# A change to a kernel

A Trainium2 kernel in Tile. Each change is traced through the code before it is run; then its result is given, and at the end why.

## The inputs

From the reference program:

~~~python
D_MODEL = 1024
BATCH = 1
SEQ = 512
DEPTH = 1
CHUNK = 64
CONV_CH = D_MODEL
CONV_WIDTH = 31
SG_WIDTH = D_MODEL
SG_HEADS = 8
SG_HEAD_DIM = SG_WIDTH // SG_HEADS
SG_BLOCK = 128
N_GROUPS = 4
EXPERTS_PER_GROUP = 8
N_EXPERTS = N_GROUPS * EXPERTS_PER_GROUP
TOP_K = 2
D_EXPERT = D_MODEL // 2
EXPERT_BLOCK = 256
IN_COLS = 2 * CONV_CH + 2 * SG_WIDTH + 2 * D_MODEL
EPS = 1e-6
DEPTH_2 = 2
N_META = 16
MIX_WIDTH = D_MODEL
ATTN_WIDTH = MIX_WIDTH // 2
CONV_WIDTH_2 = MIX_WIDTH - ATTN_WIDTH
HEAD_DIM = 64
N_Q_HEADS = ATTN_WIDTH // HEAD_DIM
N_KV_HEADS = 2
GROUP = N_Q_HEADS // N_KV_HEADS
KV_WIDTH = N_KV_HEADS * HEAD_DIM
CONV_GROUPS = 8
CONV_K = 3
WINDOW = 128
BLOCK = 128
LEAD_PAD = BLOCK - N_META
ROPE_THETA = 500000.0
ROT_DIM = HEAD_DIM // 4
D_FF = 4 * D_MODEL
IN_WIDTH = ATTN_WIDTH + 2 * KV_WIDTH + 3 * CONV_WIDTH_2
_drawn_inputs = setup_inputs
def setup_inputs(seed=0):
    out = dict(first_inputs(seed))
    for name, value in second_inputs(seed + 1).items():
        if name != "x":
            out[name + "_2"] = value
    return out
def setup_inputs(seed=0):
    import zlib
    import numpy as np
    out = dict(_drawn_inputs(seed))
    spreads = {}
    factors = {'sg_ln_g': 8.712,
     'b_sg': 18.482,
     'b_router_group': 50.854,
     'b_router_expert': 31.675,
     'sinks_2': 8.0,
     'conv_b': 3.312,
     'conv_ln_g': 5.864,
     'conv_ln_b': 6.898,
     'b_conv_out': 2.813,
     'sg_ln_b': 23.046,
     'b_sg_out': 3.339,
     'b_out': 3.79,
     'norm_ffn_g': 5.009}
    for name, (base, spread) in spreads.items():
        noise = np.random.default_rng([zlib.crc32(name.encode()), seed]).standard_normal(out[name].shape)
        drawn = base * np.exp(spread * noise) if base else spread * noise
        out[name] = __import__('jax').numpy.asarray(drawn.astype(out[name].dtype))
    for name, factor in factors.items():
        out[name] = (out[name] * factor).astype(out[name].dtype)
    return out
~~~

## The kernel

This version passes the check below. Parts that the changes do not touch are left out, as marked.

~~~python
from collections import deque
from contextlib import ExitStack
import numpy as np
import concourse.bacc as _bacc
import concourse.bass as bass
import concourse.tile as tile
from concourse import mybir
from concourse.bass import ds
from concourse.bass_utils import run_bass_kernel_spmd
F32 = mybir.dt.float32
F32R = mybir.dt.float32r
BF16 = mybir.dt.bfloat16
I32 = mybir.dt.int32
AF = mybir.ActivationFunctionType
ALU = mybir.AluOpType
AX = mybir.AxisListType
PSUM = bass.MemoryType.PSUM
D = 1024
KC = 8
T = 512
NT = 4
EPS = 1e-6
TAPS = 31
UNIT = 1024
NE = 32
NSTAT = 2
NHEAVY = 6
# ... lines 28 to 33 stand in the diff
        self.at, n = {}, 0
        for name, w in spec:
            self.at[name] = (n, w)
            n += w
        self.n = n
C1 = Cols([
    ("g_mix", 8), ("b_a1", 8), ("b_a2", 8), ("b_u", 8), ("b_ga", 8), ("b_gb", 8),
    ("conv_b", 8), ("cln_g", 8), ("cln_b", 8), ("b_co", 8), ("b_so", 8), ("b_out", 8),
    ("g_ffn", 8), ("g_fin", 8), ("g_sg", 8), ("conv_w", 8 * TAPS),
])
CS = Cols([
    ("ident", 128), ("tri", 128), ("ii", 64), ("eye32", 32), ("iota64", 64), ("iota128", 128), ("iota32", 32),
    ("g4", 4), ("e8", 8), ("sort", 32), ("cap", 32), ("off", 1), ("pid", 1), ("p64", 1),
])
C2 = Cols([("pre", 8), ("post", 8), ("mpre", 8), ("mpost", 8), ("ag", 4), ("cg", 4), ("cw", 12)])
class Stream:
    def __init__(self, nc, raw, parts, ahead):
        self.nc, self.raw, self.parts, self.ahead = nc, raw, parts, ahead
        self.todo, self.ready, self.split = deque(), deque(), 0
        self.late, self.lag = deque(), False
    def plan(self, *sources):
        self.todo.extend((s, True) for s in sources)
    def plan_raw(self, *sources):
        self.todo.extend((s, False) for s in sources)
    def _emit(self):
        nc = self.nc
        src, cut = self.todo.popleft()
        src = src() if callable(src) else src
        w = self.raw.tile([128, UNIT], F32, tag="raw", name="raw")
        nc.sync.dma_start(w, src)
        if not cut:
            self.ready.append((w, None))
            return
        hi = self.parts.tile([128, UNIT], F32R, tag="whi", name="whi")
        lo = self.parts.tile([128, UNIT], F32R, tag="wlo", name="wlo")
        nc.scalar.activation(hi, w, AF.Copy)
        self.late.append((lo, w, hi))
        if not self.lag:
            self.lower()
        self.ready.append((hi, lo))
        self.split += 1
    def lower(self):
        while self.late:
            lo, w, hi = self.late.popleft()
            self.nc.vector.tensor_tensor(lo, w, hi.bitcast(F32), op=ALU.subtract)
    def begin(self, n, parts):
        src, m = [self.todo.popleft()[0] for _ in range(n)], UNIT // parts
        w = [self.raw.tile([128, UNIT], F32, tag="raw", name="raw") for _ in range(n)]
        for _ in range(n):
            self.ready.append((self.parts.tile([128, UNIT], F32R, tag="whi", name="whi"),
                               self.parts.tile([128, UNIT], F32R, tag="wlo", name="wlo")))
            self.split += 1
        pieces = [(i, slice(j * m, j * m + m)) for j in range(parts) for i in range(n)]
        self.cuts = deque((w[i], self.ready[i], s) for i, s in pieces)
        return [lambda i=i, s=s: self.nc.sync.dma_start(w[i][:, s], src[i][:, s]) for i, s in pieces]
    def cut(self, n):
        for _ in range(n):
            w, (hi, lo), s = self.cuts.popleft()
            self.nc.scalar.activation(hi[:, s], w[:, s], AF.Copy)
            self.nc.vector.tensor_tensor(lo[:, s], w[:, s], hi[:, s].bitcast(F32), op=ALU.subtract)
    def get(self, ahead=None):
        self.prefetch(1 + (self.ahead if ahead is None else ahead))
        u = self.ready.popleft()
        if u[1] is not None:
            self.split -= 1
        return u
    def prefetch(self, n):
        while self.todo and (not self.ready or self.split < n and len(self.ready) - self.split < 6):
            self._emit()
class Kernel:
    def __init__(self, tc, a, dbg=None):
        self.tc, self.nc, self.a, self.dbg = tc, tc.nc, a, dbg or {}
        self.bg = deque()
    def run_bg(self, n):
        while n > 0 and self.bg:
            n -= self.bg.popleft()()
    def split(self, hi, lo, src):
        self.nc.scalar.activation(hi, src, AF.Copy)
        self.nc.vector.tensor_tensor(lo, src, hi.bitcast(F32), op=ALU.subtract)
    def mm3(self, out, whi, wlo, xhi, xlo, first, last):
# ... lines 114 to 117 left out
    def dense(self, ps, x, w=None, ks=range(KC)):
        hi, lo = w or self.ws.get()
# ... lines 120 to 172 left out
    def col(self, name, i):
        o, _ = C1.at[name]
        return self.c1[:, o + i:o + i + 1]
    TT = [(i * 128, 128) for i in range(NT)]
    def chunk(self, name, dt=F32):
        return self.ck.tile([128, T], dt, tag="ck", bufs=39, name=name)
    def bank(self, name, shape=(128, T)):
        return self.ps.tile(list(shape), F32, tag="bank", bufs=8, name=name)
    def block1(self, x1):
        nc, tc, a, ws = self.nc, self.tc, self.a, self.ws
        chunk, bank, col = self.chunk, self.bank, self.col
# ... lines 184 to 208 left out
        held = []
# ... lines 210 to 217 left out
        def later(steps, f):
            due.append([steps, f])
        def fetch(n):
            ws.lag = True
            ws.prefetch(n)
            ws.lag = False
            spend(1.13 * len(ws.late))
            later(LOWER, ws.lower)
        def products(ps, x, ahead=4):
            w = [ws.get(0) for _ in ps]
# ... lines 228 to 233 left out
        with ExitStack() as es:
            rp = es.enter_context(tc.tile_pool(name="rp1", bufs=1, side="right", reuse_waits="tile"))
            def tmp(name, dt=F32):
                return rp.tile([128, T], dt, tag="tmp", bufs=5, name=name)
            def small(name):
                return rp.tile([128, NT], F32, tag="small", bufs=4, name=name)
            act(rp.tile([128, 1], F32, name="soon"), self.eps, AF.Sqrt)
            self.warm(22)
            self.load_consts("c1", 0, 8)
            w = ws.begin(2, 2)
            loads = [lambda c=c: nc.sync.dma_start(x1[c], a["xT"][c]) for c in range(KC)]
# ... lines 245 to 249 left out
            for c in range(KC):
                if c in (0, 4):
                    ws.cut(1)
                hi, lo = chunk("gh", F32R), chunk("gl", F32R)
                act(hi, x1[c], AF.Copy, scale=col("g_mix", c))
                if c in (0, 4):
                    ws.cut(1)
                sq.append(tmp("sq"))
                act(sq[c], x1[c], AF.Square)
                stt(lo, x1[c], col("g_mix", c), hi.bitcast(F32), op0=ALU.mult, op1=ALU.subtract)
                xg.append((hi, lo))
                if c == KC - 1:
                    ws.prefetch(3)
# ... lines 263 to 265 left out
            rsb = chunk("rsb")
# ... lines 267 to 272 left out
            def rms_rows(diag):
# ... lines 274 to 276 left out
                act(rp.tile([128, 1], F32, name="early"), self.eps, AF.Sigmoid)
                bg.extend((1.3, lambda c=c: normed(c)) for c in range(KC))
                bg.append(first.pop())
            def normed(c):
                n, hl = tmp("xn"), (chunk("xnh", F32R), chunk("xnl", F32R))
                stt(n, x1[c], col("g_mix", c), rsb, op0=ALU.mult, op1=ALU.mult)
# ... lines 283 to 287 left out
            wst = rp.tile([128, 8, 128], F32, name="wst")
            rows = {}
            ones_r = rp.tile([2, 128], F32R, name="ones_r")
            act(ones_r, self.ones[:2], AF.Copy)
            ypad = TAPS - 1
            A, y = [None] * KC, x1
            def padded(name):
                return rp.tile([128, T + ypad], F32, tag="A", bufs=KC, name=name)
# ... lines 296 to 307 left out
            def sums():
                state["sums"] = 0
                for _ in done:
# ... lines 311 to 347 left out
            def cn_out(c):
                tt(y[c], y[c], state["r"], op=ALU.mult)
                act(y[c], y[c], AF.Silu, bias=col("cln_b", c), scale=col("cln_g", c))
                yn.append((chunk("yh", F32R), chunk("yl", F32R)))
# ... lines 352 to 370 left out
            for c in range(KC):
# ... lines 372 to 400 left out
                if c == 4:
                    for h in range(2):
                        def row(i, n=1):
                            return bass.AP(tensor=a["rows"].tensor, offset=a["rows"].offset + i * D + h * T, ap=[[0, n], [1, T]])
                        rows["v", h] = chunk("bv")[:2], chunk("bvh", F32R)[:2], chunk("bvl", F32R)[:2]
                        nc.gpsimd.dma_start(rows["v", h][0], row(0, 2))
                        for i in (1, 2):
                            rows[i, h] = chunk("sgr")[:2]
# ... lines 409 to 415 left out
            v = [[None] * 2 for _ in range(NT)]
            st = rp.tile([128, NT, 2, 6], F32, name="st")
            for h in range(2):
                pv = [bank("pv") for _ in range(NT)]
                for q in range(4):
                    hi, lo = ws.get(0)
# ... lines 422 to 434 left out
                for t in range(NT):
                    v[t][h] = chunk("v")
# ... lines 437 to 440 left out
            mv = rp.tile([128, NT, 2], F32, name="mv")
# ... lines 442 to 456 left out
            sgb = [chunk("sgb") for _ in range(2)]
# ... lines 458 to 464 left out
            for c in range(KC):
                p = bank("p")
                products([p], xn)
                uc = chunk("u")
# ... lines 469 to 483 left out
            def head(h):
# ... lines 485 to 493 left out
                s[h] = chunk("sh", F32R), chunk("sl", F32R)
                lag(*s[h], sv)
            mixb = []
            def gate_b(c):
                p = bank("p")
                products([p], xn)
                mixb.append(chunk("gb") if c < 6 else padded("gb")[:, :T])
# ... lines 501 to 518 left out
            for c in range(KC):
                p = bank("p")
                products([p], xn)
                ga.append(chunk("ga"))
# ... lines 523 to 527 left out
            def conv_out(c, p):
                stt(ga[c], p, col("b_co", c), ga[c], op0=ALU.add, op1=ALU.mult)
                tt(mixb[c], mixb[c], ga[c], op=ALU.add)
                mix.append((chunk("mh", F32R), chunk("ml", F32R)))
                self.split(*mix[c], mixb[c])
            p = [bank("p") for _ in range(3)]
# ... lines 534 to 540 left out
    def mixed(self, x1, mix, rp, rt):
        nc = self.nc
        wr = rp.tile([128, KC, 4 + NE], F32, name="wr")
        nc.sync.dma_start(wr, self.a["wr"])
        x = []
        for c in range(KC):
            x.append(self.chunk("x0"))
            nc.sync.dma_start(x[c], self.a["xT"][c])
        acc, hg = self.chunk("acc"), [None] * KC
        tok = rt.tile([128, NT, D], F32, name="tok")
        pl = [self.bank("pl") for _ in range(NT)]
# ... lines 552 to 559 left out
        early = [self.bank("p") for _ in range(2)]
        w = [self.ws.get(2 - i) for i in range(2)]
# ... lines 562 to 564 left out
        for c in range(KC):
# ... lines 566 to 570 left out
            nc.vector.scalar_tensor_tensor(x1[c], p, self.col("b_out", c), x[c], op0=ALU.add, op1=ALU.add)
            hg[c] = self.chunk("hg")
            nc.vector.tensor_scalar(hg[c], x1[c], self.col("g_ffn", c), None, op0=ALU.mult)
            if c == 0:
                nc.scalar.activation(acc, x1[c], AF.Square)
            else:
                sq = self.chunk("sq")
                nc.scalar.activation(sq, x1[c], AF.Square)
                nc.vector.tensor_tensor(acc, acc, sq, op=ALU.add)
                tokens(c - 1)
            if c == KC - 2:
                nc.scalar.activation(rp.tile([128, 1], F32, name="warm"), self.eps, AF.Sqrt)
        tokens(KC - 1)
        return acc, tok, pl
    def warm(self, n):
        p = self.bank("warm")
        for _ in range(n):
            self.nc.tensor.matmul(p.rearrange("p (a b) -> p a b", a=4), self.ones_b,
                                  self.ones_b[:, None, :].to_broadcast([128, 4, 128]), start=True, stop=True)
    def router(self, acc, tok, pl, rp):
        nc, a = self.nc, self.a
        V, tt = nc.vector, nc.vector.tensor_tensor
        def new(name, *shape, dt=F32, pool=None):
            return (pool or rp).tile([128] + list(shape), dt, name=name)
        def keep(name, *shape, dt=F32):
            return new(name, *shape, dt=dt, pool=self.cp)
        def first(name, vals, m, iota, n):
            e = new(name + "_e", NT, n)
            tt(e, vals, m[:, :, None].to_broadcast([128, NT, n]), op=ALU.is_equal)
            io = iota[:, None, :].to_broadcast([128, NT, n])
            tt(e, e, io, op=ALU.mult)
            i = new(name + "_i", NT)
            V.tensor_reduce(i, e, op=ALU.min, axis=AX.X)
            o = new(name + "_o", NT, n)
            tt(o, io, i[:, :, None].to_broadcast([128, NT, n]), op=ALU.is_equal)
            return o
        n = 4 + NE
        br = new("br", n)
        nc.sync.dma_start(br, bass.AP(tensor=a["br"].tensor, offset=a["br"].offset, ap=[[0, 128], [1, n]]))
        pr, r = self.bank("pr"), new("r", NT)
        self.rstd_cols(pr, r, self.TT, acc, self.mean[:, :1])
        L = new("L", NT, n)
        for t in range(NT):
            V.scalar_tensor_tensor(L[:, t], pl[t][:, :n], r[:, t:t + 1], br, op0=ALU.mult, op1=ALU.add)
        hh, hl = [[None] * 2 for _ in range(NT)], [[None] * 2 for _ in range(NT)]
        for h in range(2):
            for t in range(NT):
                hh[t][h] = self.chunk("hh", F32R)
                nc.scalar.activation(hh[t][h], tok[:, t, h * 512:h * 512 + 512], AF.Copy, scale=r[:, t:t + 1])
        self.hh, self.hl = hh, hl
        def lower(h):
            for t in range(NT):
                hl[t][h] = self.chunk("hl", F32R)
# ... lines 624 to 626 left out
        gm = new("gm", NT)
        V.tensor_reduce(gm, gl, op=ALU.max, axis=AX.X)
        gd = new("gd", NT, 4)
        tt(gd, gl, gm[:, :, None].to_broadcast([128, NT, 4]), op=ALU.subtract)
        og = first("g", gl, gm, self.cst("g4"), 4)
        m4 = new("m4", NT, 4, 8)
        tt(m4, el, og[:, :, :, None].to_broadcast([128, NT, 4, 8]), op=ALU.mult)
        e8 = new("e8", NT, 8)
        V.tensor_reduce(e8, m4.rearrange("p t g e -> p t e g"), op=ALU.add, axis=AX.X)
        v1, v2 = new("v1", NT), new("v2", NT)
# ... lines 637 to 641 left out
        A = []
        for i, o in enumerate((o1, o2)):
            A.append(new(f"A{i}", NT, 4, 8))
            tt(A[i], og[:, :, :, None].to_broadcast([128, NT, 4, 8]), o[:, :, None, :].to_broadcast([128, NT, 4, 8]),
               op=ALU.mult)
        A = [t.rearrange("p t g e -> p t (g e)") for t in A]
        As, Ab = new("As", NT, NE), new("Ab", NT, NE, dt=BF16)
# ... lines 649 to 660 left out
        cum, cnt = new("cum", NT, NE), new("cnt", NE)
# ... lines 662 to 666 left out
        tw, junk = new("tw", NT, NE), new("junk", NE)
        pos, perm = new("pos", NE), new("perm", 64)
        w = self.wts = [keep("w1", NT), keep("w2", NT)]
        gt = [self.chunk("gt") for _ in range(2)]
        def weights():
            ex = new("ex", NT)
# ... lines 673 to 677 left out
            gs = new("gs", NT)
# ... lines 679 to 685 left out
        def order():
            ck = new("ck", NE)
# ... lines 688 to 693 left out
            pc = new("pc", 1)
# ... lines 695 to 705 left out
        def rows():
# ... lines 707 to 709 left out
            rwT = self.chunk("rwT")
# ... lines 711 to 720 left out
        cc = new("cc", 1)
        def keys():
            kc = new("kc", NT, NE)
            pk_ = new("pkey", NE)
# ... lines 725 to 732 left out
            for i in range(2):
                kd.append(self.chunk("kd"))
                self.diag(kd[i], self.key[i], self.TT)
        def keys_rows(i):
            pb, kb = self.bank("pb"), self.chunk("keyb")
# ... lines 738 to 742 left out
        def overs():
            pn = self.bank("pn")
            nc.tensor.matmul(pn[:, :NE], cc[:NE].to_broadcast([NE, 128]), perm[:NE, :NE], start=True, stop=True)
            over, self.nov, self.oov = new("over", NE), keep("nov", NE), keep("oov", NE)
            tt(over, pn[:, :NE], self.cst("cap"), op=ALU.subtract)
            V.tensor_scalar(self.nov, over, 0.0, None, op0=ALU.is_gt)
            for i in range(1, 4):
                V.scalar_tensor_tensor(self.nov, over, float(128 * i), self.nov, op0=ALU.is_gt, op1=ALU.add)
# ... lines 751 to 771 left out
    def places():
# ... lines 773 to 775 left out
        while heavies or lights:
            if heavies and (n % 3 < 2 or len(lights) < 2):
                groups.append([heavies.pop(0)] + ([lights.pop(0)] if lights else []))
            else:
                groups.append([lights.pop(0) for _ in range(min(2, len(lights)))])
# ... lines 781 to 783 left out
    def steps(groups):
        out, due = [], None
        for g, blocks in enumerate(groups):
            for b, ps in enumerate(blocks):
# ... lines 788 to 791 left out
                due = ("down", g, b, 0)
        return out + [due]
    def expert_units(self):
        we, nc = self.a["we"], self.nc
        state = {}
        def src(p, j):
            def get():
                if p < NSTAT:
                    return we[p, j]
                if p not in state:
                    state[p] = nc.sync.value_load(self.eoi[0:1, p:p + 1], min_val=0, max_val=NE - 1)
                return we[ds(state[p], 1), j].rearrange("o p n -> (o p) n")
            return get
        groups = self.groups = self.places()
        for kind, g, b, q in self.steps(groups):
            if kind == "gu":
                self.ws.plan(*[src(groups[g][b][q], j) for j in range(8)])
            else:
                self.ws.plan_raw(*[src(p, 8 + j) for j in range(4) for p in groups[g][b]])
    def setup(self, g):
# ... lines 812 to 814 left out
        for i in range(2):
            pt = self.chunk("P", F32R)[:, :2 * nb * 128].rearrange("p (t n) -> p t n", t=2)
            for b, ps in enumerate(blocks):
                n = len(ps)
                m = 128 // n
                io = self.cst("iota128", m)
                self.nc.vector.tensor_tensor(
                    pt[:, :, b * 128:b * 128 + 128].rearrange("p t (q j) -> p t q j", q=n),
                    io[:, None, None, :].to_broadcast([128, 2, n, m]),
                    table[:, 2 * i:2 * i + 2, ps[0]:ps[0] + n, None].to_broadcast([128, 2, n, m]), op=ALU.is_equal)
            P += [pt[:, 0], pt[:, 1]]
        self.xg[g] = [[self.chunk("xg", F32R) for _ in range(4)] for _ in blocks]
        self.onehot[g] = P
    def gather(self, g, *cs):
        blocks, P = self.groups[g], self.onehot[g]
        n = 128 * len(blocks)
        pg = [self.bank("pg") for _ in cs]
        for s, src in enumerate((self.hh, self.hl)):
            for p, c in zip(pg, cs):
                for t in range(NT):
                    self.nc.tensor.matmul(p[:, s * n:s * n + n], src[t][c // 4][:, (c % 4) * 128:(c % 4) * 128 + 128],
                                          P[t], start=t == 0, stop=t == NT - 1)
        for p, c in zip(pg, cs):
            for b, ps in enumerate(blocks):
                q = len(ps)
                dst = self.xg[g][b][c // 2].rearrange("p (c q s j) -> p c q s j", c=2, q=q, s=2)[:, c % 2]
                view = p[:, :2 * n].rearrange("p (s b q j) -> p b q s j", s=2, b=len(blocks), q=q)[:, b]
                self.nc.scalar.activation(dst, view, AF.Copy)
    def experts(self, x1, rp, rest):
        nc, ws = self.nc, self.ws
        V, mm = nc.vector, nc.tensor.matmul
        groups, xg, onehot = self.groups, self.xg, self.onehot
        wsl, hs, made = {}, {}, {}
        def setup_weights(g):
            table = self.rwp if g else self.rw
            pw = self.bank("pw")
            for b, ps in enumerate(groups[g]):
                m = 128 // len(ps)
                for q, p in enumerate(ps):
                    for t in range(NT):
                        mm(pw[q * m:q * m + m, b:b + 1], onehot[g][t][:, b * 128 + q * m:b * 128 + q * m + m].bitcast(F32),
                           table[:, t, NE + p:NE + p + 1], start=t == 0, stop=t == NT - 1)
            wsl[g] = rp.tile([128, 2], F32, tag="wsl", bufs=4, name="wsl")
            V.tensor_copy(wsl[g][:, :len(groups[g])], pw[:, :len(groups[g])])
        def gu(g, b, q, fill):
            pg, pu = self.bank("gate"), self.bank("up")
            light = len(groups[g][b]) == 2
            for j in range(8):
                hi, lo = ws.get()
                po = (pg, pu)[j % 2]
                for kk in range(2):
                    c = 2 * (j // 2) + kk
                    xt, s = xg[g][b][c // 2], slice(kk * 512, kk * 512 + 512)
                    if light:
                        xh = xt[:, kk * 256 + q * 128:kk * 256 + q * 128 + 128]
                    else:
                        xh, xl = xt[:, kk * 256:kk * 256 + 128], xt[:, kk * 256 + 128:kk * 256 + 256]
                    mm(po, xh, hi[:, s], start=c == 0, stop=False)
                    mm(po, xh, lo[:, s], start=False, stop=c == KC - 1 and light)
                    if not light:
                        mm(po, xl, hi[:, s], start=False, stop=c == KC - 1)
                fill(j)
            gs, us = self.chunk("gs"), self.chunk("us")
            nc.scalar.activation(gs, pg, AF.Copy)
            V.tensor_copy(us, pu)
            return gs, us
        def hidden(g, b, q, gs, us):
            light = len(groups[g][b]) == 2
            m, eye = (64, self.cst("ii")) if light else (128, self.ident)
            if light:
                t = self.bank("gT")
                pt = [t[:, :256], t[:, 256:]]
            else:
                pt = [self.bank("gT"), self.bank("uT")]
            for src, dst in zip((gs, us), pt):
                for f in range(4):
                    mm(dst[:, f * m:(f + 1) * m], src[:, f * 128:(f + 1) * 128], eye, start=True, stop=True)
            h = hs[g, b, q] = self.chunk("hs")[:, :4 * m]
            nc.scalar.activation(h, pt[0], AF.Silu)
            V.tensor_tensor(h, h, pt[1], op=ALU.mult)
        def to_tokens(g, b):
            ps = groups[g][b]
            base = rp.tile([128, 1], F32, tag="base", bufs=2, name="base")
            V.tensor_scalar(base, self.cst("pid" if len(ps) == 1 else "p64"), float(ps[0] * KEY), None, op0=ALU.add)
            pt = self.chunk("PT", F32R)
# ... lines 900 to 912 stand in the diff
                        mm(py[i][q * m:q * m + m], hs[g, b, q][:, k * m:k * m + m], w[q][:, i * 512:i * 512 + 512],
                           start=k == 0, stop=k == 3)
                slot(n)
            ys, wc = [], wsl[g][:, b:b + 1]
            for h in range(2):
                yh = rp.tile([128, T], F32R, tag="y", bufs=12, name="yh")
                yl = rp.tile([128, T], F32R, tag="y", bufs=12, name="yl")
                nc.scalar.activation(yh, py[h], AF.Copy, scale=wc)
                V.scalar_tensor_tensor(yl, py[h], wc, yh.bitcast(F32), op0=ALU.mult, op1=ALU.subtract)
                ys.append((yh, yl))
            return ys, pt
        def combine(batch, c):
            pc = self.bank("pc")
            last = len(batch) - 1
            for n, (ys, pt) in enumerate(batch):
                yh, yl = ys[c // 4]
                s = slice((c % 4) * 128, (c % 4) * 128 + 128)
                mm(pc, yh[:, s], pt, start=n == 0, stop=False)
                mm(pc, yl[:, s], pt, start=False, stop=n == last)
            V.tensor_tensor(x1[c], x1[c], pc, op=ALU.add)
        class Spread:
            def __init__(self):
                self.pieces, self.left, self.credit = deque(), 1, 0.0
            def put(self, pieces, slots, wait):
                self.pieces.extend(pieces)
                self.left, self.credit, self.wait = slots, 0.0, wait
            def slot(self, n=1):
                if self.pieces:
                    self.left -= n
                    self.wait -= n
                    if self.wait < 0:
                        self.credit += n * len(self.pieces) / max(self.left + n, 1)
                        self.run(int(self.credit + 1e-6))
            def run(self, n):
                for _ in range(min(n, len(self.pieces))):
                    self.credit -= 1
                    self.pieces.popleft()()
        gathers, combines = Spread(), Spread()
        def slot(n=1):
            gathers.slot(n)
            combines.slot(n)
        def later(batch):
            if batch:
                combines.run(99)
                combines.put([lambda c=c: combine(batch, c) for c in range(KC)], 32, 4)
        rest = deque(rest)
        batch, prev = [], None
        steps = self.steps(groups)
        n_gu = 0
        for i, (kind, g, b, q) in enumerate(steps):
            if kind == "down":
                final = i == len(steps) - 1
                if final:
                    later(batch)
                    batch = []
# ... lines 968 to 979 stand in the diff
                if g + 1 < len(groups):
                    self.setup(g + 1)
                    ahead = sum(8 for s in steps[i:] if s[0] == "gu" and s[1] == g)
                    ahead += sum(4 * len(groups[s[1]][s[2]]) for s in steps[i:] if s[0] == "down" and s[1] < g)
                    ahead += sum(4 * len(ps) for ps in groups[g][:-1])
                    gathers.put([lambda g=g, c=c: self.gather(g + 1, c) for c in range(KC)]
                                + [lambda g=g: setup_weights(g + 1)], ahead - 1, 1)
                if n_gu == 1:
                    rest.appendleft(lambda: setup_weights(0))
            def fill(j):
                if j == 1 and prev:
                    hidden(*prev)
                if rest and (n_gu or j in (3, 5, 7)) and j > 1:
                    rest.popleft()()
                slot()
            prev = (g, b, q) + gu(g, b, q, fill)
            n_gu += 1
    def overflow(self, x1, rp):
        nc, tc = self.nc, self.tc
        V, mm = nc.vector, nc.tensor.matmul
        tt, ts, stt = V.tensor_tensor, V.tensor_scalar, V.scalar_tensor_tensor
        ctr = rp.tile([128, 1], F32, name="ctr")
        V.memset(ctr, 0.0)
        n = nc.values_load(self.ntot[0:1, 0:1], min_val=0, max_val=NE + 16)
        with tc.For_i(0, n, 1):
            def new(name, *shape, dt=F32):
                return rp.tile([128] + list(shape), dt, name=name)
            d, m, kk = new("od", NE), new("om", NE), new("ok", NE)
            ts(d, self.oov, ctr, -1.0, op0=ALU.subtract, op1=ALU.mult)
            tt(m, self.nov, d, op=ALU.is_gt)
            stt(m, d, 0.0, m, op0=ALU.is_ge, op1=ALU.mult)
            stt(kk, self.cst("iota32"), float(KEY), self.cst("cap"), op0=ALU.mult, op1=ALU.add)
            stt(kk, d, 128.0, kk, op0=ALU.mult, op1=ALU.add)
            key, ef, ei = new("okey", 1), new("oef", 1), new("oei", 1, dt=I32)
            stt(kk, kk, 1.0, m, op0=ALU.mult, op1=ALU.mult, accum_out=key)
            stt(m, m, 1.0, self.eo, op0=ALU.mult, op1=ALU.mult, accum_out=ef)
# ... lines 1016 to 1022 stand in the diff
                s = slice(t * 128, t * 128 + 128)
                k0, k1 = (self.key[i][:, t:t + 1] for i in range(2))
                w0, w1 = (self.wts[i][:, t:t + 1] for i in range(2))
                ts(P[:, s], io, k0, None, op0=ALU.is_equal)
                stt(P[:, s], io, k1, P[:, s], op0=ALU.is_equal, op1=ALU.add)
                ts(Pw[:, s], io, k0, w0, op0=ALU.is_equal, op1=ALU.mult)
                ts(Pt[:, s], io, k1, w1, op0=ALU.is_equal, op1=ALU.mult)
            tt(Pw, Pw, Pt, op=ALU.add)
            pw = self.bank("pw")
            for t in range(NT):
                mm(pw[:, 0:1], Pw[:, t * 128:t * 128 + 128], self.ones[:, 0:1], start=t == 0, stop=t == NT - 1)
            wc = new("owc", 1)
            V.tensor_copy(wc, pw[:, 0:1])
            xs = []
            for q in range(2):
                p = self.bank("pg")
                for j in range(4):
                    o = p[:, j * 128:j * 128 + 128]
                    for t in range(NT):
                        for i, src in enumerate((self.hh, self.hl)):
                            mm(o, src[t][q][:, j * 128:j * 128 + 128].bitcast(F32), P[:, t * 128:t * 128 + 128],
                               start=t + i == 0, stop=t + i == NT)
                xs.append(self.chunk("ox"))
                V.tensor_copy(xs[q], p)
            pgu = [self.bank("gate"), self.bank("up")]
            def weights(j, h):
                w = self.chunk("ow")
                nc.sync.dma_start(w, self.a["we"][ds(e, 1), j].rearrange("o p n -> (o p) n")[:, h * 512:h * 512 + 512])
                return w
            for j in range(8):
                for h in range(2):
                    c = 2 * (j // 2) + h
                    mm(pgu[j % 2], xs[c // 4][:, (c % 4) * 128:(c % 4) * 128 + 128], weights(j, h),
                       start=c == 0, stop=c == KC - 1)
            gus, pT = [], []
            for i in range(2):
                gus.append(self.chunk("ogu"))
                V.tensor_copy(gus[i], pgu[i])
                pT.append(self.bank("oT"))
                for f in range(4):
                    mm(pT[i][:, f * 128:f * 128 + 128], gus[i][:, f * 128:f * 128 + 128], self.ident, start=True, stop=True)
            hid = self.chunk("oh")
            nc.scalar.activation(hid, pT[0], AF.Silu)
            tt(hid, hid, pT[1], op=ALU.mult)
            py = [self.bank("y0"), self.bank("y1")]
            for k in range(4):
                for h in range(2):
                    mm(py[h], hid[:, k * 128:k * 128 + 128], weights(8 + k, h), start=k == 0, stop=k == 3)
            base = new("obase", 1)
            ts(base, self.cst("pid"), key, None, op0=ALU.add)
            PT = self.chunk("oPT")
            ts(PT, self.keyb[0], base, None, op0=ALU.is_equal)
            stt(PT, self.keyb[1], base, PT, op0=ALU.is_equal, op1=ALU.add)
            ys = [self.chunk("oy") for _ in range(2)]
            for h in range(2):
                ts(ys[h], py[h], wc, None, op0=ALU.mult)
            for c in range(KC):
                pc = self.bank("pc")
                mm(pc, ys[c // 4][:, (c % 4) * 128:(c % 4) * 128 + 128], PT, start=True, stop=True)
                tt(x1[c], x1[c], pc, op=ALU.add)
    NM = 16
    N2 = 528
    MID = 272
    T2 = ([(0, 16), (16, 128), (144, 128)], [(272, 128), (400, 128)])
    def chunk2(self, name, dt=F32):
        return self.c2.tile([128, self.N2], dt, tag="c2", bufs=42, name=name)
    def pair(self, name):
        return self.p2.tile([128, 2, 512], F32, tag="mm", bufs=3, name=name)
    def b2(self, name):
        return self.p2.tile([128, 512], F32, tag="b", bufs=2, name=name)
    def half(self, meta, hf):
        return slice(self.MID, self.N2) if hf else slice(0 if meta else self.NM, self.MID)
    def tiles2(self, meta, hf):
        return self.T2[hf][(0 if meta or hf else 1):]
    def cols2(self, meta):
        return slice(0 if meta else self.NM, self.N2)
    def whole(self, ps, meta):
        if meta:
            n = self.N2 // 2
            return ps[:, :, :n], lambda t: t.rearrange("p (a n) -> p a n", a=2)
# ... lines 1103 to 1118 left out
    def dense2(self, x, meta=True, hook=None):
        u, ps = self.ws.get(), self.pair("p")
# ... lines 1121 to 1134 left out
    def leave(self, x, meta, evac, chain, make, late=0):
        us, ps = [self.ws.get(2) for _ in range(3)], [self.pair("p") for _ in range(3)]
        makers = [self.Maker(*make(hf)) for hf in range(2)]
        for hf in range(2):
            cols = self.half(meta, hf)
            w = cols.stop - cols.start
            for i in range(3):
# ... lines 1142 to 1153 left out
                if hf and i == 0:
                    self.ws.prefetch(3)
        return makers
    def enter(self, x, meta, chain, makers, evac, order=range(KC)):
        us, ps = [self.ws.get(2 - i) for i in range(3)], [self.pair("p") for _ in range(3)]
        for hf in range(2):
            cols = self.half(meta, hf)
            w = cols.stop - cols.start
            def hook(n):
# ... lines 1163 to 1168 left out
                else:
                    makers[1].step()
                    if n == 7:
                        self.ws.prefetch(1)
# ... lines 1173 to 1176 left out
        self.ws.prefetch(2)
    class Chain:
        def __init__(self, k, mean, meta, cols=None):
            self.k, self.mean, self.meta, self.cols = k, mean, meta, cols
            self.acc = [k.c2.tile([128, k.MID], F32, tag="acc", bufs=4, name="acc") for _ in range(2)]
# ... lines 1182 to 1187 left out
        def add(self, hf, src):
# ... lines 1189 to 1194 left out
            sq = k.c2.tile([128, k.MID], F32, tag="sq", bufs=2, name="sq")
# ... lines 1196 to 1198 left out
        def stats(self, hf):
# ... lines 1200 to 1202 left out
            pr, r = k.b2("pr"), k.c2.tile([128, 4], F32, tag="r", bufs=6, name="r")
            for i, (o, _) in enumerate(tiles):
# ... lines 1205 to 1217 left out
        def diag(self, hf, r, tiles):
            k, nc = self.k, self.k.nc
            self.d[hf] = d = k.c2.tile([128, k.MID], F32, tag="d", bufs=2, name="d")
# ... lines 1221 to 1234 left out
        def squares(k, r, meta):
            out, o = [], 0 if meta else 1
            for n in (3 - o, 2):
                t = k.c2.tile([128, 4], F32, tag="pw", bufs=4, name="pw")
# ... lines 1239 to 1242 left out
        def powers(self):
            k, nc = self.k, self.k.nc
            out = []
            for hf in range(2):
# ... lines 1247 to 1249 left out
                t = [k.c2.tile([128, 4], F32, tag="pw", bufs=4, name="pw") for _ in range(2)]
                for i, (o, _) in enumerate(tiles):
# ... lines 1252 to 1258 left out
    def col2(self, l, name, i):
        o, _ = C2.at[name]
# ... lines 1261 to 1268 left out
    def block2(self, h, out):
# ... lines 1270 to 1275 left out
        x2 = [t[:, NM:] for t in h]
# ... lines 1277 to 1290 left out
        of, op = C1.at["g_fin"][0], C2.at["pre"][0]
# ... lines 1292 to 1294 left out
        def squares(c):
            g = self.col("g_fin", c)
            if c == 0:
                act(sg[:, NM:], x2[c], AF.Square, scale=g)
                act(sg[:, :NM], h[c][:, :NM], AF.Square)
                act(sx[:, NM:], x2[c], AF.Square)
                return
            s, t = self.chunk2("sq"), self.chunk2("sq")
            act(s[:, NM:], x2[c], AF.Square, scale=g)
            act(s[:, :NM], h[c][:, :NM], AF.Square)
            act(t[:, NM:], x2[c], AF.Square)
            tt(sg, sg, s, op=ALU.add)
            tt(sx[:, NM:], sx[:, NM:], t[:, NM:], op=ALU.add)
        def first(c):
            hl = self.hl2("a")
            act(hl[0][:, NM:], x2[c], AF.Copy, scale=gg[:, c:c + 1])
            stt(hl[1][:, NM:], x2[c], gg[:, c:c + 1], hl[0][:, NM:].bitcast(F32), op0=ALU.mult, op1=ALU.subtract)
# ... lines 1312 to 1316 left out
        us, ps = [self.ws.get(2 - i) for i in range(3)], [self.pair("p") for _ in range(3)]
# ... lines 1318 to 1324 left out
        self.ws.prefetch(2)
# ... lines 1326 to 1329 left out
        def factors():
            pr, r = self.b2("pr"), self.c2.tile([128, 3, 5], F32, name="rf")
            for i, (o, _) in enumerate(self.T2[0] + self.T2[1]):
# ... lines 1333 to 1357 left out
        for l in range(2):
# ... lines 1359 to 1363 left out
            def residual(c):
                stt(x2[c], x2[c], self.col("g_fin", c), state["Rx"][:, NM:], op0=ALU.mult, op1=ALU.mult)
# ... lines 1366 to 1400 left out
            vtok, vmeta = self.chunk2("vtok"), self.c2.tile([128, 128], F32, tag="vm", bufs=1, name="vm")
# ... lines 1402 to 1417 left out
            yA = self.c2.tile([128, 4, N2], F32, tag="yA", bufs=1, name="yA")
            class Tile:
                pass
            def scores(u, j):
                if j == 0:
                    u.S, u.pT = [[None] * 2 for _ in range(2)], {}
                    u.sm = self.c2.tile([128, 4, 4, 2], F32, tag="sm", bufs=3, name="sm")
# ... lines 1425 to 1454 left out
            def flip(u, n, kv):
                nq, (k0, kn, _) = u.nq, u.blocks[n]
# ... lines 1457 to 1539 left out
            for i in range(3, 15):
                p, view = self.dense2(aa, meta if i < 6 or i == 14 else True,
                                      lambda n: [f() for f in work.get((i, n), ())])
# ... lines 1543 to 1702 left out
    on = (d < 16)[:, None]
# ... lines 1704 to 1732 left out
    o = {}
    o["xT"] = np.ascontiguousarray(f("x")[0].T.reshape(KC, 128, T))
    o["cs"] = shape_consts()
    vals = {
        "g_mix": cols(f("norm_mix_g")[0]), "b_a1": cols(bb[0]), "b_a2": cols(bb[1]), "b_u": cols(bb[2]),
        "b_ga": cols(bb[4]), "b_gb": cols(bb[5]), "conv_b": cols(f("conv_b")[0]),
        "cln_g": cols(f("conv_ln_g")[0]), "cln_b": cols(f("conv_ln_b")[0]),
        "b_co": cols(f("b_conv_out")[0]), "b_so": cols(f("b_sg_out")[0]), "b_out": cols(f("b_out")[0]),
        "g_ffn": cols(f("norm_ffn_g")[0]), "g_fin": cols(f("norm_final_g")),
        "g_sg": cols(f("sg_ln_g")[0]),
        "conv_w": f("conv_w")[0].reshape(TAPS, KC, 128).transpose(2, 1, 0).reshape(128, -1),
    }
    o["c1"] = np.concatenate([vals[n] for n in C1.at], axis=1)
    o["rows"] = np.stack([bb[3], f("sg_ln_b")[0], f("b_sg")[0].reshape(-1)])
    o["wsT"] = f("w_sg")[0].transpose(2, 0, 1)
    o["w1"] = np.concatenate([
        units_dense(interleave(blocks[1], blocks[0])),
        units_rows(blocks[3], 512),
        units_dense(blocks[2]),
        units_dense(blocks[5][:, :4 * 128]), units_dense(interleave(blocks[5][:, 4 * 128:], f("w_sg_out")[0][:, :4 * 128])),
        units_dense(f("w_sg_out")[0][:, 4 * 128:]),
        units_dense(blocks[4]), units_dense(f("w_conv_out")[0]), units_dense(f("w_out")[0]),
    ])
    o["wr"] = np.concatenate([f("w_router_group")[0], f("w_router_expert")[0]], axis=1).reshape(KC, 128, -1).transpose(1, 0, 2)
    o["br"] = np.concatenate([f("b_router_group")[0], f("b_router_expert")[0]])[None]
    gate, up, dn = f("w_expert_gate")[0], f("w_expert_up")[0], f("w_expert_down")[0]
    we = np.empty((NE, 12, 128, UNIT), np.float32)
    for j, w in ((0, gate), (1, up)):
        we[:, j:8:2] = w.reshape(NE, 4, 2, 128, 512).transpose(0, 1, 3, 2, 4).reshape(NE, 4, 128, UNIT)
    we[:, 8:] = dn.reshape(NE, 4, 128, D)
    o["we"] = we
    heads = np.concatenate([np.arange(n * 64, n * 64 + 64) for n in HEADS])
    o["rope"], o["rot"], o["mask"] = rope_consts()
    o["metaT"] = f("meta_tokens_2").T.reshape(KC, 128, 16)
    o["sinks"] = f("sinks_2")[:, HEADS]
    c2, w2 = [], []
    for l in range(2):
        v = {
            "pre": cols(f("mix_pre_g_2")[l]), "post": cols(f("mix_post_g_2")[l]), "mpre": cols(f("mlp_pre_g_2")[l]),
            "mpost": cols(f("mlp_post_g_2")[l]), "ag": cols(f("attn_out_g_2")[l][heads]), "cg": cols(f("conv_out_g_2")[l]),
            "cw": f("conv_w_2")[l].reshape(3, 4, 128).transpose(2, 0, 1).reshape(128, 12),
        }
        c2.append(np.concatenate([v[n] for n in C2.at], axis=1))
        w = f("w_in_2")[l]
        wq, wk, wv, wb, wc, wh = np.split(w, [512, 640, 768, 1280, 1792], axis=1)
        w2.append(units_dense(np.concatenate([wk, wv, wq[:, heads], interleave(wc, wh), wb], axis=1)))
        wo = f("w_out_2")[l]
        w2.append(units_dense(np.concatenate([wo[:512][heads], wo[512:]], axis=0)))
        up, dn = f("w_up_2")[l], f("w_down_2")[l]
        for qt in range(4):
            w2.append(units_dense(up[:, qt * D:(qt + 1) * D]))
            w2.append(units_dense(dn[qt * D:(qt + 1) * D]))
    o["c2"], o["w2"] = np.stack(c2, axis=1), np.concatenate(w2)
    return {k: np.ascontiguousarray(v) for k, v in o.items()}
def body(tc, a):
    nc = tc.nc
    with ExitStack() as es:
        k = Kernel(tc, a)
        cp = es.enter_context(tc.tile_pool(name="cp", bufs=1))
        raw = es.enter_context(tc.tile_pool(name="raw", bufs=8))
        parts = es.enter_context(tc.tile_pool(name="parts", bufs=5))
        es.enter_context(tc.manual_schedule())
        k.consts(cp)
        k.ws = Stream(nc, raw, parts, 3)
        k.ws.plan(*[a["w1"][i] for i in range(a["w1"].shape[0])])
        k.expert_units()
        k.ws.plan(*[a["w2"][i] for i in range(a["w2"].shape[0])])
        h = [cp.tile([128, Kernel.N2], F32, tag=f"h{c}", name=f"h{c}") for c in range(KC)]
        x2 = [t[:, Kernel.NM:] for t in h]
        for c in range(KC):
            nc.gpsimd.dma_start(h[c][:, :Kernel.NM], a["metaT"][c])
        nc.gpsimd.dma_start(k.c2t, a["c2"])
        with ExitStack() as e1:
            k.ck = e1.enter_context(tc.tile_pool(name="ck", bufs=1))
            k.ps = e1.enter_context(tc.tile_pool(name="ps", bufs=1, space=PSUM))
            mix = k.block1(x2)
            with tc.tile_pool(name="rs", bufs=1, side="right", reuse_waits="tile") as rs:
                with tc.tile_pool(name="rt", bufs=1, side="right", reuse_waits="tile") as rt:
                    acc, tok, pl = k.mixed(x2, mix, rs, rt)
                    begin, rest = k.router(acc, tok, pl, rs)
# ... lines 1813 to 1820 stand in the diff
def kernel(**inputs):
    arrays = pack(inputs)
    nc = _bacc.Bacc("TRN2", target_bir_lowering=False, num_devices=1)
    a = {n: nc.dram_tensor(f"in_{n}", v.shape, F32, kind="ExternalInput").ap() for n, v in arrays.items()}
    a["out"] = nc.dram_tensor("out_0", [KC, 128, T], F32, kind="ExternalOutput").ap()
    with tile.TileContext(nc) as tc:
        body(tc, a)
    r = run_bass_kernel_spmd(nc, [{f"in_{n}": v for n, v in arrays.items()}], core_ids=[0])
    return np.ascontiguousarray(r.results[0]["out_0"].reshape(D, T).T)[None]
~~~

## The check

Each version is built for the chip and then run in the instruction-level simulator with its race detector on. The run must end, and the outputs must be finite and agree with the reference within bounds. A version can fail by a data race, a semaphore race, a deadlock, NaN or inf, wrong values, a read of memory that it has not written, or a refusal by the build. The simulator fills memory that was never written with NaN and refuses most reads of bytes that still belong to an earlier tile. Tile gives a tile its slot at its first write; tiles of one tag take their slots in the order in which the code first writes them, while other ready work may be reordered; a deadlock over slots is found when the kernel is built.

## Change 1, to the kernel above

~~~diff
--- before.py
+++ after.py
@@ -28,6 +28,7 @@
 KEY = 1024
 EARLY = 3
 STEP = 0.66
+LATE = 2
 LOWER = 3
 class Cols:
     def __init__(self, spec):
@@ -900,13 +901,15 @@
             V.tensor_scalar(pt, self.keyb[0], base, None, op0=ALU.is_equal)
             V.scalar_tensor_tensor(pt, self.keyb[1], base, pt.bitcast(F32), op0=ALU.is_equal, op1=ALU.add)
             return pt
-        def down(g, b):
+        def down(g, b, final):
             n = len(groups[g][b])
             m = 128 // n
             pt = to_tokens(g, b)
             py = [self.bank("y0"), self.bank("y1")]
             for k in range(4):
-                w = [ws.get()[0] for _ in range(n)]
+                w = [ws.get(0 if final else None)[0] for _ in range(n)]
+                if final and k == 3:
+                    ws.prefetch(LATE)
                 for h in range(2):
                     for q in range(n):
                         i = (h + q) % 2
@@ -968,12 +971,13 @@
                     combines.run(len(combines.pieces) - 5)
                     hidden(*prev)
                     combines.run(len(combines.pieces) - 3)
-                batch.append(down(g, b))
+                batch.append(down(g, b, final))
                 if len(batch) == 2 or final:
                     later(batch)
                     batch = []
                 if final:
                     combines.run(99)
+                    self.overflow(x1, rp)
                 continue
             if n_gu == 1 or n_gu > 1 and b == q == 0:
                 gathers.run(99)
@@ -1016,7 +1020,7 @@
             V.tensor_copy(ei, ef)
             ts(ctr, ctr, 1.0, None, op0=ALU.add)
             e = nc.sync.value_load(ei[0:1, 0:1], min_val=0, max_val=NE - 1)
-            io = new("oio", 128)
+            io = self.chunk("oio")[:, :128]
             ts(io, self.cst("iota128"), key, None, op0=ALU.add)
             P, Pw, Pt = self.chunk("oP"), self.chunk("oPw"), self.chunk("oPt")
             for t in range(NT):
@@ -1813,8 +1817,6 @@
                     begin()
                 with tc.tile_pool(name="rp", bufs=1, side="right", reuse_waits="tile") as rp:
                     k.experts(x2, rp, rest)
-                with tc.tile_pool(name="ro", bufs=1, side="right", reuse_waits="tile") as ro:
-                    k.overflow(x2, ro)
         k.c2 = es.enter_context(tc.tile_pool(name="c2", bufs=1, reuse_waits="tile"))
         k.p2 = es.enter_context(tc.tile_pool(name="p2", bufs=1, space=PSUM, reuse_waits="tile"))
         k.block2(h, a["out"])
~~~

### Trace

1. The diff, hunk by hunk.
 - A constant `LATE = 2` is added.
 - `down` takes `final`. In the final down, weights come through `ws.get(0)`, and `ws.prefetch(LATE)` runs once at `k == 3`. This touches tags `raw` (8 slots) and `whi`/`wlo` (5 each).
 - The call becomes `down(g, b, final)`, and `self.overflow(x1, rp)` runs inside `experts` after the last `combines.run(99)`.
 - In `overflow`, `io` moves from a pool tile "oio" to `self.chunk("oio")[:, :128]`, tag `ck`, 39 slots.
 - Pool `ro` and its overflow call go. The overflow tiles now lie in `rp`.

2. The argument of `get`. `self.prefetch(1 + (self.ahead if ahead is None else ahead))` gives `prefetch(1)` for 0 and `prefetch(4)` for None, since `Stream(nc, raw, parts, 3)`. Non-final downs therefore keep their old behaviour. `final` is assigned just before the call, on the same "down" branch, so the name is bound.

3. Can `get(0)` pop an empty queue or a wrong unit? The loop condition begins with `self.todo and (not self.ready`, so an empty queue emits one unit while planned units remain. Both deques are FIFO. `steps` returns `out + [due]`, so the final down's raw units are planned after the last gate/up units and before `w2`. With n = 1 there are 4 raws and with n = 2 there are 8; each pop gets `(w, None)` and `[0]` is the raw tile. Closed by the plan order.

4. Could the new prefetch ask for a raw slot that only later code frees?
 - With n = 2, `len(self.ready) - self.split < 6` caps ready raws at 6. At the first trip (k = 0), the first pop leaves 5 and the second get may emit one more: 1 held + 6 ready = 7. After the second pop, 2 are held and 5 ready.
 - In the middle (k = 1), the two old tiles have their matmuls already written, so a new write to their slots waits only on earlier instructions.
 - At k = 3 both remaining raws are popped. Two held tiles have matmuls still to be written, and the prefetch adds at most two `w2` raws: four slots of eight.
 
 The slot supply suffices without a matmul written later.

5. Could the parts run out?
 - With n = 1, the four raws stay below 6, so the preceding gate/up gets with `ahead` 3 may already have put up to four `w2` splits in `ready`. Then `split < 1` and `split < 2` are false, and both the final gets and the `LATE` prefetch emit nothing.
 - With n = 2, split may start at 0. The late call then takes it to 2.
 - The maximum is 4 pairs in 5 slots, and `overflow` allocates neither `raw` nor `parts`.
 
 The pairs are written before the loop and read by `block2` after it. `self.lag` is False here, so `lower()` writes `lo` at once and no subtraction is deferred past the loop. The later `ws.get(2 - i)` calls fill up to three.

6. Placement of the split work. On ScalarE, `activation(hi, w, AF.Copy)` now stands before the yh copies of the final down, and on VectorE the subtraction stands before the yl op. They wait on a `w2` load whose slot does not depend on those evacuations. The PSUM banks y0/y1 are read afterwards as before. The effect is delay, not a cycle.

7. Is everything `overflow` reads complete when it is called inside `experts`? In the final trip: `down` appends, `later(batch)` flushes older combines and queues eight, and `combines.run(99)` executes all eight `V.tensor_tensor(x1[c], x1[c], pc, op=ALU.add)`. Only then comes `overflow`. `experts` had no further statement after its last step, so the instruction order on x1 is the old one. `hh`, `hl`, `key`, `keyb`, `wts`, `nov`, `oov` have the same writers as before; `nov` and `oov` come from `keep`, hence `cp`. The line writing `ntot` is left out, but no code between it and its reader is removed.

8. The moved `io`. Writer: `ts(io, self.cst("iota128"), key, None, op0=ALU.add)`, a [128,128] fp32 output with a [128,1] scalar from `rp`, SBUF throughout, VectorE. Readers: the four compares per token tile, which take `io` as [128,128] against slices of 128 columns of P, Pw and Pt. Only columns 0 to 127 are read and all are written. Legal and initialised.

9. Chunk slots in the loop. Live across it: 8 hh, 8 hl, 2 keyb, 18 in all. An iteration creates 1 oio, 3 P tiles, 2 ox, 24 ow, 2 ogu, 1 oh, 1 oPT, 2 oy: 36 in sequence, each released by its last reader. Adding oio makes four live at the compares, 22 of 39. No tile of the loop waits for a reader written later while the slots are full. Middle and last iterations repeat the same slots, and the back edge is a full barrier in the default mode.

10. Pool removal. `ro` reused the bytes of `rp` with per-tile waits; now the overflow tiles have their own bytes in `rp`, so those reuse waits are not needed. Names ctr, od, om, ok, okey, oef, oei, owc, obase do not meet `wsl`, `base` or `y`. `rp` closes after the loop, then `rs`, then ck and ps, in nested order; `c2` and `p2` follow with `reuse_waits="tile"`.

11. Space. `rp` grows by three 128-byte tiles and six [128,1] tiles: 408 bytes, or 576 with 32-byte rounding; oio's 512 bytes stay out. The printed large parts are ck 39 × 2048 = 79872, raw 32768, parts 40960, h 16896, y 24576: 195072 bytes. The Trainium skill gives about 208 KiB usable, about 212,800, leaving about 17,700 for `cp`, `rs` and the small rp tiles. `rs` and `cp` contents are partly left out, so the total cannot be formed; block1 already needs tmp 10240 + A 17344 + wst 4096, with no `rs`. This remains the one open point.

12. PSUM. The loop's banks use the same 8-slot tag as before, and y0/y1 of the final down have been evacuated by the yh/yl pair that the combines consumed. No new bank pairing appears.

13. Weighing. No certain fault arises from the printed lines. The riskiest new access is the overflow tiles beside the live `rp` tiles, closed for data by distinct tags and by `combines.run(99)` before the call; their few hundred bytes could still be refused. The forecast is a pass, with a space refusal as the main alternative.

Verdict before the run: it passes the check (chance of passing: 73 in 100).

### Result

The version passed the check.

## Why change 1 passed

A near version deadlocked:

~~~text
DeadlockException: Deadlock detected!
Tile oio_9487 (needed by I-9451, BassTileLoopBlock from kernel.py::1011) is waiting for a slot of tag 'ck' of pool 'ck' (bufs=39); only 23 of that tag's slots are held (by PT_8986, PT_9277, gs_9431, hh_3400, hh_3402, hh_3404, hh_3406, hh_3408, hh_3410, hh_3412, hh_3414, hl_3538, hl_3540, hl_3542, hl_3544, hl_3546, hl_3548, hl_3550, hl_3552, hs_9368, keyb_3985, keyb_4025, us_9432), but this control-flow block can't start until as many are free as its body uses.
If the tiles on a line above must be live at the same time, raise bufs= for their tag or give some of them another tag.
  line 1831, in kernel: with tile.TileContext(nc) as tc:
~~~

From that version to this one:

~~~diff
--- before.py
+++ after.py
@@ -29,5 +29,4 @@
 EARLY = 3
 STEP = 0.66
-OVER = 0
 LATE = 2
 LOWER = 3
@@ -964,8 +963,5 @@
         steps = self.steps(groups)
         n_gu = 0
-        over = len(steps) - 1 - OVER
         for i, (kind, g, b, q) in enumerate(steps):
-            if i == over:
-                self.overflow(x1, rp)
             if kind == "down":
                 final = i == len(steps) - 1
@@ -982,4 +978,5 @@
                 if final:
                     combines.run(99)
+                    self.overflow(x1, rp)
                 continue
             if n_gu == 1 or n_gu > 1 and b == q == 0:
~~~

The place most easily broken is the point where `overflow` is called, since its `tc.For_i` body takes `ck` slots. The rule comes from the message: a control-flow block "can't start until as many are free as its body uses".

In the near version `if i == over:` with `OVER = 0` puts the loop before the final step. It then finds 23 of 39 slots held: 8 hh, 8 hl, 2 keyb, 2 PT and one each of gs, us and hs. Sixteen are free, and `oio_9487` waits. The readers that would free PT, gs, us and hs are the final step's `hidden(*prev)`, `down` and combines. They are written after the loop, and `tc.manual_schedule()` keeps each engine's instructions in the order written, so neither side can go first.

Here `self.overflow(x1, rp)` stands after `combines.run(99)` inside `if final:`. By then `hidden` has read gs and us, `down` has read hs, and the combines have read every PT, the final down's own included. The loop still needs hh, hl and keyb: 18 tiles, which leaves 21 slots. The body is the same in both versions, so its need is likely between 17 and 21; the message does not print it. The call's place in the code is what keeps the version right.

On a chip. No chip run of this version is shown, and a pass in the simulator leaves that open.

The trace in hindsight. The forecast was right. Step 7 decided it, with "Only then comes `overflow`", but it used that order only for data. Step 9 correctly counts 18 live tiles and 36 created, yet tests slot reuse inside the loop and never the free slots demanded before it starts, so the margin was not checked.

Step 5 is false in "may already have put up to four `w2` splits in `ready`" by gate/up gets: `prefetch(4)` counts the unit then popped, so at most three remain. Its conclusion stands. Step 6 is off in "The effect is delay": the old final down called `ws.get()`, whose `prefetch(4)` could already write up to four such splits before the yh copies, so the change does not add them. Its conclusion that no cycle arises stands.

The pass settles the space doubt of step 11, which rested on left-out pool contents.

To carry over. When a change moves a call containing a Tile loop among steps that hold slots of a tag the loop uses, count the slots held at its entry. Check that the readers which free the others are written before it.
